# A change to a kernel

A Trainium2 kernel in Tile. Each change is traced through the code before it is run; then its result is given, and at the end why.

## The inputs

From the reference program:

~~~python
D_MODEL = 1024
BATCH = 1
SEQ = 1024
DEPTH = 1
PLE_DIM = 256
D_FF = 2816
CONV_CH = 512
CONV_K = 3
SSM_WIDTH = 512
SSM_GROUP = 16
SSM_GROUPS = SSM_WIDTH // SSM_GROUP
SSM_STATE = 64
ALPHA = (2.0 * DEPTH) ** 0.25
BETA = (8.0 * DEPTH) ** -0.25
LN_EPS = 1e-5
IN_COLS = 3 * CONV_CH + SSM_WIDTH + 2 * D_MODEL
kernel_name = "hybrid_conv_s5_macaron_deepnorm_block"
_first_inputs = setup_inputs
_narrow_inputs = setup_inputs
~~~

The reference program's inputs, by name, type and shape:

~~~text
x: float32 [1, 1024, 1024]
p: float32 [1, 1, 1024, 256]
ffn1_w_in: float32 [1, 1024, 5632]
ffn1_w_out: float32 [1, 2816, 1024]
ln1_g: float32 [1, 1024]
ln1_b: float32 [1, 1024]
mix_w_in: float32 [1, 1024, 4096]
conv_w: float32 [1, 3, 512]
conv_b: float32 [1, 512]
conv_w_out: float32 [1, 512, 1024]
ssm_lam_re: float32 [1, 32, 64]
ssm_lam_im: float32 [1, 32, 64]
ssm_log_step: float32 [1, 32]
ssm_b_re: float32 [1, 32, 64, 16]
ssm_b_im: float32 [1, 32, 64, 16]
ssm_c_re: float32 [1, 32, 16, 64]
ssm_c_im: float32 [1, 32, 16, 64]
ssm_d: float32 [1, 32, 16]
ssm_w_glu: float32 [1, 512, 2048]
mix_w_out: float32 [1, 1024, 1024]
ln2_g: float32 [1, 1024]
ln2_b: float32 [1, 1024]
ffn2_w_in: float32 [1, 1024, 5632]
ffn2_w_out: float32 [1, 2816, 1024]
ln3_g: float32 [1, 1024]
ln3_b: float32 [1, 1024]
ple_w_in: float32 [1, 256, 1024]
ple_w_gate: float32 [1, 1024, 1024]
ln4_g: float32 [1, 1024]
ln4_b: float32 [1, 1024]
~~~

## The kernel

This version passes the check below. Parts that the changes do not touch are left out, as marked.

~~~python
import math
from contextlib import ExitStack
import concourse.bass as bass
import concourse.tile as tile
from concourse import mybir
from concourse.masks import make_identity
F32 = mybir.dt.float32
F32R = mybir.dt.float32r
I32 = mybir.dt.int32
AF = mybir.ActivationFunctionType
ALU = mybir.AluOpType
P = 128
ALPHA = 2.0 ** 0.25
EPS = 1e-5
D = 1024
NT = 8
NK = 8
NFF = 22
MAGIC = 12582912.0
class Block:
    def __init__(self, ctx, tc):
        self.tc, self.nc = tc, tc.nc
        nc = self.nc
        self.bufs = dict(A8=14, Ws=7, Wh=3, Wl=3, H=4, O=4, T=6, E=3, pm=6, pt=2)
        self.sb = ctx.enter_context(tc.tile_pool(name="sb", bufs=1))
        self.ps = ctx.enter_context(tc.tile_pool(name="ps", bufs=1, space=bass.MemoryType.PSUM))
        self.dram = ctx.enter_context(tc.tile_pool(name="dram", bufs=1, space=bass.MemoryType.DRAM))
        self.region = None
        self.ident = self.c("ident", [P, P])
        make_identity(nc, self.ident)
    def open_region(self, name):
        self.close_region()
        self.region = ExitStack()
        self.rp = self.region.enter_context(self.tc.tile_pool(name=name, bufs=1))
    def close_region(self):
        if self.region is not None:
            self.region.close()
        self.region = None
    def r(self, tag, shape, bufs, dt=F32):
        return self.rp.tile(shape, dt, tag=tag, name=tag, bufs=bufs)
    def t(self, tag, shape, dt=F32, name=None):
        return self.sb.tile(shape, dt, tag=tag, name=name or tag, bufs=self.bufs[tag])
    def c(self, name, shape, dt=F32):
        return self.sb.tile(shape, dt, tag=name, name=name, bufs=1)
    def carve(self, tile_):
        used = [0]
        def take(shape, dt=F32):
            n = math.prod(shape[1:])
            v = tile_[0:shape[0], used[0]:used[0] + n]
            used[0] += n
            if dt != F32:
                v = v.bitcast(dt)
            if len(shape) == 3:
                v = v.rearrange("p (a b) -> p a b", b=shape[2])
            elif len(shape) == 4:
                v = v.rearrange("p (a b c) -> p a b c", b=shape[2], c=shape[3])
            return v
        return take
    def pm(self, shape=(P, 512)):
        return self.ps.tile(list(shape), F32, tag="pm", name="pm", bufs=self.bufs["pm"])
    def pt(self, shape=(P, 512)):
        return self.ps.tile(list(shape), F32, tag="pt", name="pt", bufs=self.bufs["pt"])
    def split(self, src, hi, lo, lo_eng=None):
        self.nc.scalar.copy(hi, src)
        (lo_eng or self.nc.vector).tensor_tensor(lo, src, hi.bitcast(F32), ALU.subtract)
    def stage(self, src, after=None):
        st = self.t("Ws", [P, 512])
        if after is not None:
            self.nc.gpsimd.tensor_copy(st[:, 0:1], after)
        self.nc.sync.dma_start(st, src)
        return st
    def split_w(self, st):
        wh, wl = self.t("Wh", [P, 512], F32R), self.t("Wl", [P, 512], F32R)
        self.split(st, wh, wl)
        return wh, wl
    def passes(self, ps, w, x, start):
        for k in range(4):
            sl = slice(k * P, (k + 1) * P)
            for i, (a, b) in enumerate(((0, 0), (0, 1), (1, 0))):
                self.nc.tensor.matmul(ps, w[a][:, sl], x[b](k), start=(start and k == 0 and i == 0),
                                      stop=(k == 3 and i == 2), skip_group_check=not start)
    def project(self, blocks, x, n_b):
        ps = [self.pm(), self.pm()]
        for kb in range(n_b):
            w = self.split_w(self.stage(blocks[kb]))
            for k in range(4):
                sl = slice(k * P, (k + 1) * P)
                for i, (a, b) in enumerate(((0, 0), (0, 1), (1, 0))):
                    for h in range(2):
                        self.nc.tensor.matmul(ps[h], w[a][:, sl], x(kb, h)[b](k),
                                              start=(kb == 0 and k == 0 and i == 0),
                                              stop=(kb == n_b - 1 and k == 3 and i == 2))
        return ps
    def load_row(self, src, hi, lo, after=None):
        for h in range(2):
            sl = slice(h * 512, (h + 1) * 512)
            self.split(self.stage(src[:, sl], after), hi[:, sl], lo[:, sl])
    def out_phase(self, hs, ws, acc, scale, bank, after=None):
        nc = self.nc
        n = len(hs)
        for s in range(NT):
            for dh in range(2):
                ps = bank()
                cols = slice(dh * 512, (dh + 1) * 512)
                for j in range(n):
                    (hh, hl), (wh, wl) = hs[j], ws[j]
                    for i, (a, b) in enumerate(((hh, wh), (hh, wl), (hl, wh))):
                        nc.tensor.matmul(ps, a[:, s * P:(s + 1) * P], b[:, cols],
                                         start=(j == 0 and i == 0), stop=(j == n - 1 and i == 2))
                nc.vector.scalar_tensor_tensor(acc[s][:, cols], ps, scale, acc[s][:, cols],
                                               ALU.mult, ALU.add)
            if after is not None:
                after(s)
    def normalize(self, acc):
        v = self.nc.vector
        def small(name, n, dt=F32):
            return self.sb.tile([P, n], dt, tag=name, name=name, bufs=2)
        st, mv = small("ln_st", 12), small("ln_mv", 2)
        for h in range(2):
            v.bn_stats(st[:, 6 * h:6 * h + 6], acc[:, h * 512:(h + 1) * 512])
        v.bn_aggr(mv, st.rearrange("p (a b) -> p a b", b=6))
        var, hv, y, t = (small(f"ln_{i}", 1) for i in "vhyt")
        v.tensor_scalar(var, mv[:, 1:2], EPS / ALPHA ** 2, None, ALU.add)
        v.tensor_scalar(hv, var, -0.5, None, ALU.mult)
        v.tensor_scalar(t.bitcast(I32), var.bitcast(I32), 1, None, ALU.logical_shift_right)
        v.tensor_scalar(y.bitcast(I32), t.bitcast(I32), -1, 0x5F3759DF, ALU.mult, ALU.add)
        for _ in range(4):
            v.scalar_tensor_tensor(t, y, hv, y, ALU.mult, ALU.mult)
            v.scalar_tensor_tensor(y, t, 1.5, y, ALU.add, ALU.mult)
        v.tensor_scalar(acc, acc, mv[:, 0:1], y, ALU.subtract, ALU.mult)
    def load_gb(self, g, b, name):
        gb = self.c(name, [P, 2, NK])
        self.nc.sync.dma_start(gb[:, 0, :], g)
        self.nc.sync.dma_start(gb[:, 1, :], b)
        return gb
    def features(self, t, gb, half, y):
        nc = self.nc
        ps = self.pt([P, 4, P])
        for k4 in range(4):
            k = half * 4 + k4
            nc.tensor.transpose(ps[:, k4, :], t[:, k * P:(k + 1) * P], self.ident)
        for k4 in range(4):
            k = half * 4 + k4
            nc.scalar.activation(y[:, k4, :], ps[:, k4, :], AF.Identity,
                                 bias=gb[:, 1, k:k + 1], scale=gb[:, 0, k:k + 1])
    def affine(self, acc, g, b):
        gps = self.nc.gpsimd
        for h in range(2):
            sl = slice(h * 512, (h + 1) * 512)
            gb = []
            for v in (g, b):
                tl = self.t("T", [P, 512], name="gb")
                gps.tensor_copy(tl[:, 0:1], acc[0][:, 0:1])
                self.nc.sync.dma_start(tl, v[sl].partition_broadcast(P))
                gb.append(tl)
            for s in range(NT):
                gps.tensor_tensor(acc[s][:, sl], acc[s][:, sl], gb[0], ALU.mult)
                gps.tensor_tensor(acc[s][:, sl], acc[s][:, sl], gb[1], ALU.add)
    def new_op(self, name):
        return self.t("A8", [P, 4, 512], F32R, name=name + "h"), self.t("A8", [P, 4, 512], F32R, name=name + "l")
    @staticmethod
    def op(pair):
        return (lambda k: pair[0][:, k, :]), (lambda k: pair[1][:, k, :])
    def plain_sink(self, blocks, gb):
        def sink(s, t):
            cols = slice((s % 4) * P, (s % 4 + 1) * P)
            for half in range(2):
                y = self.t("T", [P, 4, P])
                self.features(t, gb, half, y)
                hi, lo = blocks[half][s // 4]
                self.split(y, hi[:, :, cols], lo[:, :, cols])
        return sink
    def winograd_sink(self, xs, gb):
        kept = {}
        gps = self.nc.gpsimd
        def put(name, y, s):
            cols = slice((s % 4) * P, (s % 4 + 1) * P)
            hi, lo = xs[name]
            self.split(y, hi[:, :, cols], lo[:, :, cols])
        def sink(s, t):
            if s < 4:
                y = self.t("H", [P, 8, P], name="y")
                kept[s] = y
                for half in range(2):
                    self.features(t, gb, half, y[:, 4 * half:4 * half + 4])
                    put(("11", "21")[half], y[:, 4 * half:4 * half + 4], s)
                return
            b11, b21 = kept[s - 4][:, 0:4], kept[s - 4][:, 4:8]
            b12, b22 = self.t("T", [P, 4, P], name="b12"), self.t("T", [P, 4, P], name="b22")
            t1 = self.t("T", [P, 4, P], name="t1")
            self.features(t, gb, 0, b12)
            gps.tensor_tensor(t1, b12, b11, ALU.subtract)
            put("t1", t1, s)
            self.features(t, gb, 1, b22)
            put("22", b22, s)
            gps.tensor_tensor(b12, b22, b12, ALU.subtract)
            put("t3", b12, s)
            gps.tensor_tensor(t1, b22, t1, ALU.subtract)
            put("t2", t1, s)
            gps.tensor_tensor(t1, b21, t1, ALU.subtract)
            put("t4", t1, s)
        return sink
    def new_xs(self):
        return {n: self.new_op("x" + n) for n in ("11", "21", "t1", "t2", "t3", "22", "t4")}
    def first_operands(self, xT):
        nc = self.nc
        xs = self.new_xs()
        self.open_region("init")
        p = {}
        for n, kh, th in (("11", 0, 0), ("12", 0, 1), ("22", 1, 1), ("21", 1, 0)):
            for j in range(2):
                p[n, j] = self.r("xp", [P, 2, 512], 8)
                nc.sync.dma_start(p[n, j], xT[:, kh, th, 2 * j:2 * j + 2, :])
        def put(n, j, y):
            hi, lo = xs[n]
            self.split(y, hi[:, 2 * j:2 * j + 2], lo[:, 2 * j:2 * j + 2])
        tt = [self.t("H", [P, 2, 512], name="t1") for _ in range(2)]
        for j in range(2):
            put("11", j, p["11", j])
        for j in range(2):
            nc.gpsimd.tensor_tensor(tt[j], p["12", j], p["11", j], ALU.subtract)
            put("t1", j, tt[j])
        for j in range(2):
            nc.vector.tensor_tensor(tt[j], p["22", j], tt[j], ALU.subtract)
            put("t2", j, tt[j])
        for j in range(2):
            nc.gpsimd.tensor_tensor(p["12", j], p["22", j], p["12", j], ALU.subtract)
            put("t3", j, p["12", j])
        for j in range(2):
            put("21", j, p["21", j])
        for j in range(2):
            put("22", j, p["22", j])
        for j in range(2):
            nc.gpsimd.tensor_tensor(tt[j], p["21", j], tt[j], ALU.subtract)
            put("t4", j, tt[j])
        return xs
    def ffn(self, xs, w_in, w_out, acc, after):
        nc = self.nc
        gps, vec = nc.gpsimd, nc.vector
        def products(f):
            a11, a21, a22, a12 = (self.stage(w_in[i][kb]) for i, kb in
                                  ((f, 0), (NFF + f, 0), (NFF + f, 1), (f, 1)))
            b1, b3, b2, b4 = self.pm(), self.pm(), self.pm(), self.pm()
            def prod(ps, a, x, start=True):
                self.passes(ps, self.split_w(a), self.op(xs[x]), start)
            prod(b1, a11, "11")
            u2 = self.t("E", [P, 512], name="u2")
            nc.scalar.copy(u2, b1)
            s = self.t("Ws", [P, 512], name="s")
            gps.tensor_tensor(s, a21, a22, ALU.add)
            prod(b3, s, "t1")
            p5 = self.t("T", [P, 512], name="p5")
            nc.scalar.copy(p5, b3)
            gps.tensor_tensor(s, s, a11, ALU.subtract)
            prod(b2, s, "t2")
            vec.tensor_tensor(u2, b2, u2, ALU.add)
            gps.tensor_tensor(a21, a11, a21, ALU.subtract)
            prod(b4, a21, "t3")
            u3 = self.t("T", [P, 512], name="u3")
            vec.tensor_tensor(u3, b4, u2, ALU.add)
            gps.tensor_tensor(s, a12, s, ALU.subtract)
            prod(b1, a12, "21", start=False)
            g1 = self.t("E", [P, 512], name="g1")
            nc.scalar.activation(g1, b1, AF.Silu)
            prod(b3, s, "22", start=False)
            g2 = self.t("T", [P, 512], name="g2")
            vec.tensor_tensor(g2, b3, u2, ALU.add)
            nc.scalar.activation(g2, g2, AF.Silu)
            prod(b4, a22, "t4", start=False)
            vec.tensor_tensor(u2, b4, u2, ALU.add)
            gps.tensor_tensor(u3, u3, p5, ALU.add)
            vec.tensor_tensor(g1, g1, u2, ALU.mult)
            vec.tensor_tensor(g2, g2, u3, ALU.mult)
            return g1, g2
        def finish(gs):
            hh, hl = self.t("H", [P, D], F32R, name="hh"), self.t("H", [P, D], F32R, name="hl")
            for h in range(2):
                sl = slice(h * 512, (h + 1) * 512)
                self.split(gs[h], hh[:, sl], hl[:, sl])
            return hh, hl
        def load_out(f):
            wh, wl = self.t("O", [P, D], F32R, name="woh"), self.t("O", [P, D], F32R, name="wol")
            self.load_row(w_out[f * P:(f + 1) * P, :], wh, wl)
            return wh, wl
        prev = None
        for c in range(NFF // 2):
            hs, ws = [], []
            for j in range(2):
                f = 2 * c + j
                g = products(f)
                if j == 0 and prev is not None:
                    self.out_phase(*prev, acc, 0.5 / ALPHA, self.pt)
                hs.append(finish(g))
                ws.append(load_out(f))
            prev = (hs, ws)
        self.out_phase(*prev, acc, 0.5 / ALPHA, self.pm, after=after)
    def exp_small(self, out, x, n, tmp):
        nc = self.nc
        v = nc.vector
        xc, k, r, p, ki = (self.r1(f"{tmp}_{i}", [P, n], I32 if i == "ki" else F32)
                           for i in ("xc", "k", "r", "p", "ki"))
        v.tensor_scalar(xc, x, -88.0, 89.0, ALU.max, ALU.min)
        v.tensor_scalar(k, xc, 1.4426950408889634, MAGIC, ALU.mult, ALU.add)
        v.tensor_scalar(k, k, -MAGIC, None, ALU.add)
        v.scalar_tensor_tensor(r, k, -0.693359375, xc, ALU.mult, ALU.add)
        v.scalar_tensor_tensor(r, k, 2.12194440e-4, r, ALU.mult, ALU.add)
        v.tensor_scalar(p, r, 1.0 / 5040, None, ALU.mult)
        for c in (1.0 / 720, 1.0 / 120, 1.0 / 24, 1.0 / 6, 0.5, 1.0):
            v.scalar_tensor_tensor(p, p, c, r, ALU.add, ALU.mult)
        v.tensor_scalar(p, p, 1.0, None, ALU.add)
        v.tensor_scalar(k, k, 127.0, None, ALU.add)
        v.tensor_copy(ki, k)
        v.tensor_scalar(ki, ki, 23, None, ALU.logical_shift_left)
        v.tensor_tensor(out, p, ki.bitcast(F32), ALU.mult)
# ... lines 315 to 352 left out
    def r1(self, name, shape, dt=F32):
        return self.scratch(shape, dt)
    def cmul(self, v, outr, outi, ar, ai, br, bi, t0, t1):
        v.tensor_tensor(outr, ar, br, ALU.mult)
        v.tensor_tensor(t0, ai, bi, ALU.mult)
        v.tensor_tensor(outi, ar, bi, ALU.mult)
        v.tensor_tensor(t1, ai, br, ALU.mult)
        v.tensor_tensor(outr, outr, t0, ALU.subtract)
        v.tensor_tensor(outi, outi, t1, ALU.add)
    def ssm_params(self, prm, dsk):
        nc = self.nc
        v = nc.vector
        G = 16
# ... lines 366 to 413 left out
        v.tensor_tensor(u0, nr, lim, ALU.mult)
        v.tensor_tensor(qi, qi, u0, ALU.subtract)
        v.tensor_tensor(qi, qi, den, ALU.mult)
        self.s_q = (qr, qi)
    def ssm_quarter(self, q, uk, sT, prm):
        nc = self.nc
        gps, vec = nc.gpsimd, nc.vector
        g0 = 4 * q
        gs = slice(g0, g0 + 4)
        pw = [x[:, gs, :] for x in self.s_pw]
        B4 = [P, 4, 8, 16]
        take = self.carve(self.t("E", [P, 512], name="bc"))
        bc = take([P, 4, 64]).rearrange("p a (b c) -> p a b c", c=16)
        nc.sync.dma_start(bc, prm[:, q])
        cc = [bc[:, 2], bc[:, 3]]
        bbt = take([P, 2, 4, 16])
        t0, t1 = self.t("T", [P, 4, 16]), self.t("T", [P, 4, 16])
        self.cmul(gps, bbt[:, 0], bbt[:, 1], bc[:, 0], bc[:, 1],
                  *(x[:, gs].unsqueeze(2).broadcast_to([P, 4, 16]) for x in self.s_q), t0, t1)
        bb = [bbt[:, 0], bbt[:, 1]]
        def outer(dst, x, p0):
            xr, xi = (a.unsqueeze(2).broadcast_to(B4) for a in x)
            pr, pi = (a[:, :, p0:p0 + 8].unsqueeze(3).broadcast_to(B4) for a in pw)
            t0, t1 = self.t("T", B4), self.t("T", B4)
            self.cmul(gps, dst[:, 0], dst[:, 1], pr, pi, xr, xi, t0, t1)
        L = self.r("RR", [P, 2, 4, 8, 16], 3)
        outer(L, bb, 0)
        CP = self.r("RR", [P, 2, 4, 8, 16], 3)
# ... lines 442 to 449 left out
        for ri in range(2):
            gps.memset(bd[ri][0:64, :, 1], 0.0)
            gps.memset(bd[ri][64:128, :, 0], 0.0)
            for h in range(2):
                hp = slice(64 * h, 64 * h + 64)
                nc.scalar.mul(bd[ri][hp, :, h], CP[hp, ri], 1.0 if ri == 0 else -1.0)
        bbd = [self.t("T", [P, 4, 2, 16], name="bbd") for _ in range(2)]
        for ri in range(2):
            gps.memset(bbd[ri], 0.0)
            for h in range(2):
                hp = slice(64 * h, 64 * h + 64)
                nc.scalar.mul(bbd[ri][hp, :, h, :], bb[ri][hp], 1.0 if ri == 0 else -1.0)
                gd = self.dram.tile([8, 16, 240], F32, tag=f"gd{q}", name=f"gd{q}")
        gdv = gd.rearrange("(g h) j r -> (h j) g r", h=2)
        for g2 in range(0, 4, 2):
            gp = self.t("E", [32, 2, 15, 16], name="gp")
            gps.memset(gp[:, :, 0:7, :], 0.0)
            for g in (g2, g2 + 1):
                ps = self.pt([P, 512])[0:32, 0:128]
                lts = [b[:, g].rearrange("p a b -> p (a b)") for b in bbd]
                for ri in range(2):
# ... lines 471 to 478 left out
        Tm = self.r("RS", [P, 8, P], 5)
# ... lines 480 to 483 left out
        z = [self.sb.tile([P, 2, 4, 1], F32, tag="rz", name="rz", bufs=3)]
# ... lines 485 to 488 left out
        while m < P:
# ... lines 490 to 494 left out
            if m < P:
                zn = self.sb.tile([P, 2, 4, 1], F32, tag="rz", name="rz", bufs=3)
                self.cmul(gps, zn[:, 0], zn[:, 1], zr, zi, zr, zi, t0[:, :, 0:1], t1[:, :, 0:1])
                z.append(zn)
        rho = self.t("T", [P, 4, P], name="rho")
        gps.tensor_copy(rho, self.s_rho[:, gs].unsqueeze(2).broadcast_to([P, 4, P]))
        gps.memset(rho[:, :, 0:1], 0.0)
        ub = self.t("O", [P, 8, P], name="ub")
        for h in range(2):
            ps = self.pt([P, 4, P])
            for g in range(4):
                nc.tensor.transpose(ps[:, g, :], uk[:, 4 * h + g].rearrange("p a b -> p (a b)"), self.ident)
            nc.scalar.copy(ub[:, 4 * h:4 * h + 4, :], ps)
        w = []
        for ri in range(2):
            ps = self.pt([P, 4, P])
            for g in range(4):
                for h in range(2):
                    nc.tensor.matmul(ps[64 * h:64 * h + 64, g, :], Bst[:, ri, g, 64 * h:64 * h + 64],
                                     ub[:, 2 * g + h, :], start=True, stop=True)
            w.append(ps)
        e = self.r("RR", [P, 2, 4, P], 3)
# ... lines 517 to 528 left out
        X = self.r("RR", [P, 2, 4, P], 3)
        gps.memset(X[:, :, :, 0:1], 0.0)
        n = P - 1
        ta, tb = self.t("T", [P, 4, P]), self.t("T", [P, 4, P])
        self.cmul(vec, X[:, 0, :, 1:], X[:, 1, :, 1:], vs[:, 0, :, :n], vs[:, 1, :, :n],
                  c[:, :, :n], s[:, :, :n], ta[:, :, :n], tb[:, :, :n])
        sg = self.t("O", [P, 8, 8, 16], name="sg")
        for b in range(2):
            ps = self.pt([P, 2, 256])
            for j in range(2):
                g = 2 * b + j
                for h in range(2):
                    o = ps[:, j, 128 * h:128 * h + 128]
                    nc.tensor.matmul(o, ub[:, 2 * g + h, :], Tm[:, 2 * g + h, :], start=True, stop=False)
                    for ri in range(2):
                        nc.tensor.matmul(o, X[:, ri, g, :], bd[ri][:, g, h].rearrange("p a b -> p (a b)"),
                                         start=False, stop=(ri == 1))
            for j in range(2):
                nc.scalar.activation(
                    sg[:, :, 4 * b + 2 * j:4 * b + 2 * j + 2, :].rearrange("p s g i -> p g s i"),
                    ps[:, j].rearrange("p (g s i) -> p g s i", g=2, s=8), AF.Gelu_apprx_tanh)
        if q < 2:
            st = self.t("A8", [P, 2, D], F32R, name="sT")
            hi, lo = st[:, 0, :], st[:, 1, :]
        else:
            hi, lo = self.t("H", [P, D], F32R, name="sTh"), self.t("H", [P, D], F32R, name="sTl")
        for h in range(2):
            ps = self.pt([P, 4, P])
            for s4 in range(4):
                nc.tensor.transpose(ps[:, s4, :], sg[:, 4 * h + s4].rearrange("p a b -> p (a b)"), self.ident)
            sl = slice(h * 512, (h + 1) * 512)
            pf = ps.rearrange("p a b -> p (a b)")
            self.split(pf, hi[:, sl], lo[:, sl])
        sT.append((hi, lo))
    def mixer(self, xb, a, spill):
# ... lines 564 to 573 left out
        uk = [self.t("H", [P, 8, 8, 16], name=f"uk{i}") for i in range(4)]
        for s in range(NT):
            ps = self.pm()
            cols = slice((s % 4) * P, (s % 4 + 1) * P)
            for k in range(NK):
                w, xx = self.op(wsu[k // 4]), x(k // 4, s // 4)
                for i, (p, q) in enumerate(((0, 0), (0, 1), (1, 0))):
                    nc.tensor.matmul(ps, xx[p](k % 4)[:, cols], w[q](k % 4),
                                     start=(k == 0 and i == 0), stop=(k == NK - 1 and i == 2))
            for q in range(4):
                nc.scalar.copy(uk[q][:, :, 7 - s, :],
                               ps[:, q * P:(q + 1) * P].rearrange("p (g j) -> p g j", j=16))
        self.ssm_params(a["ssm_prm"], a["ssm_dsk"])
        sT, qT, m1d, gs = [], [], [], []
        def conv_tile(ct):
            cc = self.project(a["w_mix"][4 + ct], x, 2)
            v = self.t("O", [P, NT, P], name="v")
            for h in range(2):
                nc.scalar.copy(v[:, 4 * h:4 * h + 4].rearrange("p a b -> p (a b)"), cc[h])
            ch = self.project(a["w_mix"][8 + ct], x, 2)
            for h in range(2):
                vv = v[:, 4 * h:4 * h + 4].rearrange("p a b -> p (a b)")
                nc.vector.tensor_tensor(vv, ch[h], vv, ALU.mult)
            wrap = self.sb.tile([P, 2, P], F32, tag="wrap", name="wrap", bufs=1)
            nc.vector.memset(wrap[:, :, 0:1], 0.0)
            nc.vector.tensor_copy(wrap[:, :, 1:P], v[:, 6:8, 0:P - 1])
            cb = self.project(a["w_mix"][ct], x, 2)
            qt = self.t("A8", [P, 2, D], F32R, name="qT")
            w = [self.cw[:, ct, i:i + 1] for i in range(4)]
            for h in range(2):
                z = self.t("T", [P, 4, P], name="z")
                nc.scalar.activation(z, v[:, 4 * h:4 * h + 4], AF.Identity, bias=w[3], scale=w[2])
                for lag in (1, 2):
                    tap = w[2 - lag]
                    if h == 0:
                        nc.vector.scalar_tensor_tensor(z[:, 0:lag], wrap[:, 2 - lag:2], tap, z[:, 0:lag],
                                                       ALU.mult, ALU.add)
                        nc.vector.scalar_tensor_tensor(z[:, lag:4], v[:, 0:4 - lag], tap, z[:, lag:4],
                                                       ALU.mult, ALU.add)
                    else:
                        nc.vector.scalar_tensor_tensor(z, v[:, 4 - lag:8 - lag], tap, z, ALU.mult, ALU.add)
                zf = z.rearrange("p a b -> p (a b)")
                nc.vector.tensor_tensor(zf, cb[h], zf, ALU.mult)
                self.split(zf, qt[:, 0, halves[h]], qt[:, 1, halves[h]])
            qT.append((qt[:, 0, :], qt[:, 1, :]))
        for ct in range(4):
            conv_tile(ct)
            self.ssm_quarter(ct, uk[ct], sT, a["ssm_bc"])
        for dt in range(8):
            gc = self.project(a["w_mix"][16 + dt], x, 2)
            yc = self.project(a["w_co"][dt], rows(qT), 1)
            md = self.dram.tile([P, D], F32, tag=f"m1_{dt}", name=f"m1_{dt}")
            for h in range(2):
                g = self.t("T", [P, 512], name="gc")
                nc.scalar.activation(g, gc[h], AF.Sigmoid)
                nc.vector.tensor_tensor(g, yc[h], g, ALU.mult)
                nc.sync.dma_start(md[:, halves[h]], g)
            m1d.append(md)
        self.open_region("res2")
        for dt in range(8):
            ps = self.project(a["w_mix"][24 + dt], x, 2)
            g = self.r("acc", [P, D], NT)
            for h in range(2):
                nc.scalar.activation(g[:, halves[h]], ps[h], AF.Sigmoid)
            gs.append(g)
        merged, wout = [], {}
        def out_row(dt, hi, lo):
            self.load_row(a["mix_w_out"][dt * P:(dt + 1) * P, :], hi, lo, after=gs[7][:, 0:1])
            wout[dt] = (hi, lo)
        for dt in range(8):
            ga = self.project(a["w_glu"][dt], rows(sT), 1)
            gb = self.project(a["w_glu"][8 + dt], rows(sT), 1)
            mt = self.t("A8", [P, 2, D], F32R, name="mt")
            for h in range(2):
                m1 = self.stage(m1d[dt][:, halves[h]])
                sg = self.t("T", [P, 512], name="sg")
                nc.scalar.activation(sg, gb[h], AF.Sigmoid)
                nc.vector.tensor_tensor(sg, ga[h], sg, ALU.mult)
                nc.gpsimd.tensor_tensor(sg, sg, gs[dt][:, halves[h]], ALU.mult)
                nc.gpsimd.tensor_tensor(sg, sg, m1, ALU.add)
                self.split(sg, mt[:, 0, halves[h]], mt[:, 1, halves[h]])
            merged.append((mt[:, 0, :], mt[:, 1, :]))
            if dt < 4:
                wt = self.t("A8", [P, 2, D], F32R, name="wt")
                out_row((7, 0, 1, 2)[dt], wt[:, 0, :], wt[:, 1, :])
        acc = []
        for s in range(NT):
            r = self.r("acc", [P, D], NT)
            nc.gpsimd.tensor_copy(r[:, 0:1], merged[s][0][:, 0:1].bitcast(F32))
            nc.sync.dma_start(r, spill[s])
            acc.append(r)
        for tag, dts in (("H", (3, 4)), ("O", (5, 6))):
            for dt in dts:
                out_row(dt, self.t(tag, [P, D], F32R, name="wt"), self.t(tag, [P, D], F32R, name="wt"))
        for chunk in ((7, 0, 1, 2, 3, 4), (5, 6)):
            args = ([merged[i] for i in chunk], [wout[i] for i in chunk], acc, 1.0 / ALPHA, self.pm)
            if chunk[0] == 7:
                self.out_phase(*args)
        return acc, args
    def run(self, a, out):
        nc = self.nc
        xs = self.first_operands(a["xT"])
        self.eye32 = self.c("eye32", [32, 16])
        nc.vector.tensor_tensor(self.eye32, self.ident[0:32, 0:16], self.ident[0:32, 16:32], ALU.add)
        self.cw = self.c("convw", [P, 4, 4])
        nc.sync.dma_start(self.cw, a["convw"])
        gbT = [self.load_gb(a[f"ln{i}_gT"], a[f"ln{i}_bT"], f"gbT{i}") for i in (1, 2, 3)]
        self.open_region("res")
        acc = []
        for s in range(NT):
            r = self.r("acc", [P, D], NT)
            nc.sync.dma_start(r, a["x_tok"][:, s, :])
            acc.append(r)
        def then(acc, make, sink):
            state = {}
            def after(s):
                if s == 0:
                    state["x"] = make()
                    state["sink"] = sink(state["x"])
                self.normalize(acc[s])
                state["sink"](s, acc[s])
            return state, after
        plain = lambda: [[self.new_op("x") for _ in range(2)] for _ in range(2)]
        state, after = then(acc, plain, lambda x: self.plain_sink(x, gbT[0]))
        self.ffn(xs, a["ffn1_w_in"], a["ffn1_w_out"], acc, after)
        self.affine(acc, a["ln1_g"], a["ln1_b"])
        spill = []
        for s in range(NT):
            sp = self.dram.tile([P, D], F32, tag=f"x1_{s}", name=f"x1_{s}")
            nc.sync.dma_start(sp, acc[s])
            spill.append(sp)
        acc, last = self.mixer(state["x"], a, spill)
        state, after = then(acc, self.new_xs, lambda x: self.winograd_sink(x, gbT[1]))
        self.out_phase(*last, after=after)
        self.affine(acc, a["ln2_g"], a["ln2_b"])
        state2, after = then(acc, plain, lambda x: self.plain_sink(x, gbT[2]))
        self.ffn(state["x"], a["ffn2_w_in"], a["ffn2_w_out"], acc, after)
        self.affine(acc, a["ln3_g"], a["ln3_b"])
        xb = state2["x"]
        wg = [[None] * NK for _ in range(2)]
        ops = [self.new_op("wg") for _ in range(2)]
        wp = [self.t("A8", [P, 2, D], F32R, name="wp") for _ in range(2)]
        def load_wg(dh, k, hi, lo):
            self.split(self.stage(a["ple_w_gate"][k * P:(k + 1) * P, dh * 512:(dh + 1) * 512]), hi, lo)
            wg[dh][k] = (hi, lo)
        for k in range(NK):
            load_wg(0, k, ops[k // 4][0][:, k % 4, :], ops[k // 4][1][:, k % 4, :])
        for k in range(2):
            self.load_row(a["ple_w_in"][k * P:(k + 1) * P, :], wp[0][:, k, :], wp[1][:, k, :])
        for k in range(0, NK, 2):
            hi, lo = self.t("H", [P, 2, 512], F32R, name="wgh"), self.t("O", [P, 2, 512], F32R, name="wgl")
            for j in range(2):
                load_wg(1, k + j, hi[:, j, :], lo[:, j, :])
        gb4 = []
        for v in ("ln4_g", "ln4_b"):
            for h in range(2):
                tl = self.t("Ws", [P, 512], name="gb4")
                nc.gpsimd.tensor_copy(tl[:, 0:1], xb[1][1][1][:, 3, 511:512].bitcast(F32))
                nc.sync.dma_start(tl, a[v][h * 512:(h + 1) * 512].partition_broadcast(P))
                gb4.append(tl)
        for s in range(NT):
            cols = slice((s % 4) * P, (s % 4 + 1) * P)
            if s % 2 == 0:
                pp = self.split_w(self.stage(a["pT"][:, s // 2]))
            pcol = lambda k: slice((2 * (s % 2) + k) * P, (2 * (s % 2) + k + 1) * P)
            for dh in range(2):
                sl = slice(dh * 512, (dh + 1) * 512)
# ... lines 741 to 747 left out
                for k in range(2):
                    for i, (p, q) in enumerate(((0, 0), (0, 1), (1, 0))):
                        nc.tensor.matmul(pe, pp[p][:, pcol(k)], wp[q][:, k, sl], start=(k == 0 and i == 0),
                                         stop=(k == 1 and i == 2))
                sg = self.t("T", [P, 512], name="sg")
                nc.scalar.activation(sg, pg, AF.Sigmoid)
                nc.vector.tensor_tensor(sg, pe, sg, ALU.mult)
                nc.vector.scalar_tensor_tensor(acc[s][:, sl], sg, 1.0 / ALPHA, acc[s][:, sl], ALU.mult, ALU.add)
            self.normalize(acc[s])
            for dh in range(2):
                sl = slice(dh * 512, (dh + 1) * 512)
                nc.vector.tensor_tensor(acc[s][:, sl], acc[s][:, sl], gb4[dh], ALU.mult)
                nc.vector.tensor_tensor(acc[s][:, sl], acc[s][:, sl], gb4[2 + dh], ALU.add)
                nc.sync.dma_start(out[:, s, sl], acc[s][:, sl])
        self.close_region()
_LAYOUT = [
    "x_tok", "xT", "pT", "ffn1_w_in", "ffn1_w_out", "w_mix", "w_su", "convw", "w_co", "ssm_prm", "ssm_bc", "ssm_dsk",
    "w_glu", "mix_w_out", "ffn2_w_in", "ffn2_w_out", "ple_w_in", "ple_w_gate",
    "ln1_g", "ln1_b", "ln2_g", "ln2_b", "ln3_g", "ln3_b", "ln4_g", "ln4_b",
    "ln1_gT", "ln1_bT", "ln2_gT", "ln2_bT", "ln3_gT", "ln3_bT",
]
def lay_out(np, i):
    def blocks(w):
        k, n = w.shape
        return w.reshape(k // 512, 4, P, n // P, P).transpose(3, 0, 2, 1, 4).reshape(n // P, k // 512, P, 512)
# ... lines 773 to 803 left out
def kernel(**inputs):
# ... lines 805 to 809 left out
    aps = {n: nc.dram_tensor(f"in_{n}", v.shape, mybir.dt.from_np(v.dtype), kind="ExternalInput").ap()
           for n, v in data.items()}
    out = nc.dram_tensor("out_0", (P, NT, D), F32, kind="ExternalOutput").ap()
# ... lines 813 to 817 left out
~~~

## The check

Each version is built for the chip and then run in the instruction-level simulator with its race detector on. The run must end, and the outputs must be finite and agree with the reference within bounds. A version can fail by a data race, a semaphore race, a deadlock, NaN or inf, wrong values, a read of memory that it has not written, or a refusal by the build. The simulator fills memory that was never written with NaN and refuses most reads of bytes that still belong to an earlier tile. Tile gives a tile its slot at its first write; tiles of one tag take their slots in the order in which the code first writes them, while other ready work may be reordered; a deadlock over slots is found when the kernel is built. The race detector takes semaphore waits and drains, with what follows from them, as order. Queue order serves between TensorE's matmuls and transposes, except in the row-tile case below; on another engine it does not order a compute instruction's write after an earlier compute instruction's read, whatever the distance. It also counts as data races, when nothing orders them, two engines on one PSUM bank and 32-partition quadrant, reads included; two matmuls from different row tiles of one tiling mode into one bank and quadrant; and two Pool instructions in which different Q7 cores both read or both write the same 16 partitions, the cores being counted from each operand's start partition. A wait on an engine's compute instruction covers its earlier compute instructions. Most reads of SBUF or PSUM bytes last written under another tensor's name are refused, padding included.

## Change 1, to the kernel above

~~~diff
--- before.py
+++ after.py
@@ -124,10 +124,11 @@
         v.tensor_scalar(hv, var, -0.5, None, ALU.mult)
         v.tensor_scalar(t.bitcast(I32), var.bitcast(I32), 1, None, ALU.logical_shift_right)
         v.tensor_scalar(y.bitcast(I32), t.bitcast(I32), -1, 0x5F3759DF, ALU.mult, ALU.add)
-        for _ in range(4):
+        for _ in range(3):
             v.scalar_tensor_tensor(t, y, hv, y, ALU.mult, ALU.mult)
             v.scalar_tensor_tensor(y, t, 1.5, y, ALU.add, ALU.mult)
-        v.tensor_scalar(acc, acc, mv[:, 0:1], y, ALU.subtract, ALU.mult)
+        v.scalar_tensor_tensor(t, mv[:, 0:1], -1.0, y, ALU.mult, ALU.mult)
+        self.nc.scalar.activation(acc, acc, AF.Identity, bias=t, scale=y)
     def load_gb(self, g, b, name):
         gb = self.c(name, [P, 2, NK])
         self.nc.sync.dma_start(gb[:, 0, :], g)
@@ -168,7 +169,7 @@
                 y = self.t("T", [P, 4, P])
                 self.features(t, gb, half, y)
                 hi, lo = blocks[half][s // 4]
-                self.split(y, hi[:, :, cols], lo[:, :, cols])
+                self.split(y, hi[:, :, cols], lo[:, :, cols], self.nc.gpsimd)
         return sink
     def winograd_sink(self, xs, gb):
         kept = {}
@@ -202,44 +203,52 @@
         return sink
     def new_xs(self):
         return {n: self.new_op("x" + n) for n in ("11", "21", "t1", "t2", "t3", "22", "t4")}
-    def first_operands(self, xT):
+    def first_operands(self, xT, w_in):
         nc = self.nc
         xs = self.new_xs()
         self.open_region("init")
-        p = {}
-        for n, kh, th in (("11", 0, 0), ("12", 0, 1), ("22", 1, 1), ("21", 1, 0)):
+        p, w = {}, {}
+        for item in ("11", (0, 0), "21", (0, 1), "12", (NFF, 0), (NFF, 1), "22"):
+            if isinstance(item, tuple):
+                w[item] = self.stage(w_in[item[0]][item[1]])
+                continue
+            kh, th = int(item[0]) - 1, int(item[1]) - 1
             for j in range(2):
-                p[n, j] = self.r("xp", [P, 2, 512], 8)
-                nc.sync.dma_start(p[n, j], xT[:, kh, th, 2 * j:2 * j + 2, :])
+                p[item, j] = self.r("xp", [P, 2, 512], 8)
+                nc.sync.dma_start(p[item, j], xT[:, kh, th, 2 * j:2 * j + 2, :])
         def put(n, j, y):
             hi, lo = xs[n]
             self.split(y, hi[:, 2 * j:2 * j + 2], lo[:, 2 * j:2 * j + 2])
         tt = [self.t("H", [P, 2, 512], name="t1") for _ in range(2)]
+        eng = (nc.vector, nc.gpsimd)
         for j in range(2):
             put("11", j, p["11", j])
         for j in range(2):
-            nc.gpsimd.tensor_tensor(tt[j], p["12", j], p["11", j], ALU.subtract)
+            put("21", j, p["21", j])
+        for j in range(2):
+            eng[j].tensor_tensor(tt[j], p["12", j], p["11", j], ALU.subtract)
             put("t1", j, tt[j])
         for j in range(2):
-            nc.vector.tensor_tensor(tt[j], p["22", j], tt[j], ALU.subtract)
+            eng[j].tensor_tensor(tt[j], p["22", j], tt[j], ALU.subtract)
             put("t2", j, tt[j])
         for j in range(2):
-            nc.gpsimd.tensor_tensor(p["12", j], p["22", j], p["12", j], ALU.subtract)
+            eng[j].tensor_tensor(p["12", j], p["22", j], p["12", j], ALU.subtract)
             put("t3", j, p["12", j])
-        for j in range(2):
-            put("21", j, p["21", j])
         for j in range(2):
             put("22", j, p["22", j])
         for j in range(2):
-            nc.gpsimd.tensor_tensor(tt[j], p["21", j], tt[j], ALU.subtract)
+            eng[j].tensor_tensor(tt[j], p["21", j], tt[j], ALU.subtract)
             put("t4", j, tt[j])
-        return xs
-    def ffn(self, xs, w_in, w_out, acc, after):
+        return xs, [w[0, 0], w[NFF, 0], w[NFF, 1], w[0, 1]]
+    def ffn(self, xs, w_in, w_out, acc, before_out, after, staged=None):
         nc = self.nc
         gps, vec = nc.gpsimd, nc.vector
         def products(f):
-            a11, a21, a22, a12 = (self.stage(w_in[i][kb]) for i, kb in
-                                  ((f, 0), (NFF + f, 0), (NFF + f, 1), (f, 1)))
+            if f == 0 and staged is not None:
+                a11, a21, a22, a12 = staged
+            else:
+                a11, a21, a22, a12 = (self.stage(w_in[i][kb]) for i, kb in
+                                      ((f, 0), (NFF + f, 0), (NFF + f, 1), (f, 1)))
             b1, b3, b2, b4 = self.pm(), self.pm(), self.pm(), self.pm()
             def prod(ps, a, x, start=True):
                 self.passes(ps, self.split_w(a), self.op(xs[x]), start)
@@ -292,6 +301,8 @@
                     self.out_phase(*prev, acc, 0.5 / ALPHA, self.pt)
                 hs.append(finish(g))
                 ws.append(load_out(f))
+                if f == 0:
+                    acc = before_out()
             prev = (hs, ws)
         self.out_phase(*prev, acc, 0.5 / ALPHA, self.pm, after=after)
     def exp_small(self, out, x, n, tmp):
@@ -422,7 +433,10 @@
         gs = slice(g0, g0 + 4)
         pw = [x[:, gs, :] for x in self.s_pw]
         B4 = [P, 4, 8, 16]
-        take = self.carve(self.t("E", [P, 512], name="bc"))
+        et = self.t("E", [P, 512], name="bc")
+        if q:
+            gps.tensor_copy(et[:, 0:1], self.last_Tm[:, 0, 0:1])
+        take = self.carve(et)
         bc = take([P, 4, 64]).rearrange("p a (b c) -> p a b c", c=16)
         nc.sync.dma_start(bc, prm[:, q])
         cc = [bc[:, 2], bc[:, 3]]
@@ -499,6 +513,7 @@
         rho = self.t("T", [P, 4, P], name="rho")
         gps.tensor_copy(rho, self.s_rho[:, gs].unsqueeze(2).broadcast_to([P, 4, P]))
         gps.memset(rho[:, :, 0:1], 0.0)
+        self.last_Tm = Tm
         ub = self.t("O", [P, 8, P], name="ub")
         for h in range(2):
             ps = self.pt([P, 4, P])
@@ -532,7 +547,7 @@
         ta, tb = self.t("T", [P, 4, P]), self.t("T", [P, 4, P])
         self.cmul(vec, X[:, 0, :, 1:], X[:, 1, :, 1:], vs[:, 0, :, :n], vs[:, 1, :, :n],
                   c[:, :, :n], s[:, :, :n], ta[:, :, :n], tb[:, :, :n])
-        sg = self.t("O", [P, 8, 8, 16], name="sg")
+        sg = self.t("H", [P, 8, 8, 16], name="sg")
         for b in range(2):
             ps = self.pt([P, 2, 256])
             for j in range(2):
@@ -551,7 +566,7 @@
             st = self.t("A8", [P, 2, D], F32R, name="sT")
             hi, lo = st[:, 0, :], st[:, 1, :]
         else:
-            hi, lo = self.t("H", [P, D], F32R, name="sTh"), self.t("H", [P, D], F32R, name="sTl")
+            hi, lo = self.t("O", [P, D], F32R, name="sTh"), self.t("O", [P, D], F32R, name="sTl")
         for h in range(2):
             ps = self.pt([P, 4, P])
             for s4 in range(4):
@@ -587,7 +602,7 @@
         sT, qT, m1d, gs = [], [], [], []
         def conv_tile(ct):
             cc = self.project(a["w_mix"][4 + ct], x, 2)
-            v = self.t("O", [P, NT, P], name="v")
+            v = self.t("H", [P, NT, P], name="v")
             for h in range(2):
                 nc.scalar.copy(v[:, 4 * h:4 * h + 4].rearrange("p a b -> p (a b)"), cc[h])
             ch = self.project(a["w_mix"][8 + ct], x, 2)
@@ -655,35 +670,38 @@
             merged.append((mt[:, 0, :], mt[:, 1, :]))
             if dt < 4:
                 wt = self.t("A8", [P, 2, D], F32R, name="wt")
-                out_row((7, 0, 1, 2)[dt], wt[:, 0, :], wt[:, 1, :])
+                out_row((6, 0, 1, 2)[dt], wt[:, 0, :], wt[:, 1, :])
         acc = []
         for s in range(NT):
             r = self.r("acc", [P, D], NT)
             nc.gpsimd.tensor_copy(r[:, 0:1], merged[s][0][:, 0:1].bitcast(F32))
             nc.sync.dma_start(r, spill[s])
             acc.append(r)
-        for tag, dts in (("H", (3, 4)), ("O", (5, 6))):
+        for tag, dts in (("H", (3, 7)), ("O", (4, 5))):
             for dt in dts:
                 out_row(dt, self.t(tag, [P, D], F32R, name="wt"), self.t(tag, [P, D], F32R, name="wt"))
-        for chunk in ((7, 0, 1, 2, 3, 4), (5, 6)):
+        for chunk in ((6, 0, 1, 2, 3, 7), (4, 5)):
             args = ([merged[i] for i in chunk], [wout[i] for i in chunk], acc, 1.0 / ALPHA, self.pm)
-            if chunk[0] == 7:
+            if len(chunk) == 6:
                 self.out_phase(*args)
         return acc, args
     def run(self, a, out):
         nc = self.nc
-        xs = self.first_operands(a["xT"])
-        self.eye32 = self.c("eye32", [32, 16])
-        nc.vector.tensor_tensor(self.eye32, self.ident[0:32, 0:16], self.ident[0:32, 16:32], ALU.add)
-        self.cw = self.c("convw", [P, 4, 4])
-        nc.sync.dma_start(self.cw, a["convw"])
-        gbT = [self.load_gb(a[f"ln{i}_gT"], a[f"ln{i}_bT"], f"gbT{i}") for i in (1, 2, 3)]
-        self.open_region("res")
-        acc = []
-        for s in range(NT):
-            r = self.r("acc", [P, D], NT)
-            nc.sync.dma_start(r, a["x_tok"][:, s, :])
-            acc.append(r)
+        xs, staged = self.first_operands(a["xT"], a["ffn1_w_in"])
+        gbT, acc = [], []
+        def start():
+            self.open_region("res")
+            for s in range(NT):
+                r = self.r("acc", [P, D], NT)
+                nc.sync.dma_start(r, a["x_tok"][:, s, :])
+                acc.append(r)
+            self.eye32 = self.c("eye32", [32, 16])
+            nc.vector.tensor_tensor(self.eye32, self.ident[0:32, 0:16], self.ident[0:32, 16:32], ALU.add)
+            self.cw = self.c("convw", [P, 4, 4])
+            nc.sync.dma_start(self.cw, a["convw"])
+            for i in (1, 2, 3):
+                gbT.append(self.load_gb(a[f"ln{i}_gT"], a[f"ln{i}_bT"], f"gbT{i}"))
+            return acc
         def then(acc, make, sink):
             state = {}
             def after(s):
@@ -695,20 +713,22 @@
             return state, after
         plain = lambda: [[self.new_op("x") for _ in range(2)] for _ in range(2)]
         state, after = then(acc, plain, lambda x: self.plain_sink(x, gbT[0]))
-        self.ffn(xs, a["ffn1_w_in"], a["ffn1_w_out"], acc, after)
+        self.ffn(xs, a["ffn1_w_in"], a["ffn1_w_out"], acc, start, after, staged)
         self.affine(acc, a["ln1_g"], a["ln1_b"])
         spill = []
         for s in range(NT):
             sp = self.dram.tile([P, D], F32, tag=f"x1_{s}", name=f"x1_{s}")
             nc.sync.dma_start(sp, acc[s])
             spill.append(sp)
-        acc, last = self.mixer(state["x"], a, spill)
-        state, after = then(acc, self.new_xs, lambda x: self.winograd_sink(x, gbT[1]))
+        acc2, last = self.mixer(state["x"], a, spill)
+        state, after = then(acc2, self.new_xs, lambda x: self.winograd_sink(x, gbT[1]))
         self.out_phase(*last, after=after)
-        self.affine(acc, a["ln2_g"], a["ln2_b"])
-        state2, after = then(acc, plain, lambda x: self.plain_sink(x, gbT[2]))
-        self.ffn(state["x"], a["ffn2_w_in"], a["ffn2_w_out"], acc, after)
-        self.affine(acc, a["ln3_g"], a["ln3_b"])
+        state2, after = then(acc2, plain, lambda x: self.plain_sink(x, gbT[2]))
+        def residual():
+            self.affine(acc2, a["ln2_g"], a["ln2_b"])
+            return acc2
+        self.ffn(state["x"], a["ffn2_w_in"], a["ffn2_w_out"], acc2, residual, after)
+        self.affine(acc2, a["ln3_g"], a["ln3_b"])
         xb = state2["x"]
         wg = [[None] * NK for _ in range(2)]
         ops = [self.new_op("wg") for _ in range(2)]
@@ -752,13 +772,13 @@
                 sg = self.t("T", [P, 512], name="sg")
                 nc.scalar.activation(sg, pg, AF.Sigmoid)
                 nc.vector.tensor_tensor(sg, pe, sg, ALU.mult)
-                nc.vector.scalar_tensor_tensor(acc[s][:, sl], sg, 1.0 / ALPHA, acc[s][:, sl], ALU.mult, ALU.add)
-            self.normalize(acc[s])
+                nc.vector.scalar_tensor_tensor(acc2[s][:, sl], sg, 1.0 / ALPHA, acc2[s][:, sl], ALU.mult, ALU.add)
+            self.normalize(acc2[s])
             for dh in range(2):
                 sl = slice(dh * 512, (dh + 1) * 512)
-                nc.vector.tensor_tensor(acc[s][:, sl], acc[s][:, sl], gb4[dh], ALU.mult)
-                nc.vector.tensor_tensor(acc[s][:, sl], acc[s][:, sl], gb4[2 + dh], ALU.add)
-                nc.sync.dma_start(out[:, s, sl], acc[s][:, sl])
+                nc.vector.tensor_tensor(acc2[s][:, sl], acc2[s][:, sl], gb4[dh], ALU.mult)
+                nc.vector.tensor_tensor(acc2[s][:, sl], acc2[s][:, sl], gb4[2 + dh], ALU.add)
+                nc.sync.dma_start(out[:, s, sl], acc2[s][:, sl])
         self.close_region()
 _LAYOUT = [
     "x_tok", "xT", "pT", "ffn1_w_in", "ffn1_w_out", "w_mix", "w_su", "convw", "w_co", "ssm_prm", "ssm_bc", "ssm_dsk",
~~~

### Trace

1. Hunks in order.
- `normalize`: three Newton trips; the last line becomes a [P,1] product in `t` and a ScalarE Identity over `acc` with bias `t`, scale `y`.
- `plain_sink`: the low part moves to GpSimd.
- `first_operands(xT, w_in)`: four Ws stages mixed among eight `xp` loads; operand order and engines change (tag H for `tt`).
- `ffn`: `staged`, `before_out`; `acc` is rebound after f = 0.
- `ssm_quarter`: a GpSimd copy into the E tile from `self.last_Tm`; `last_Tm` is set after `rho`; `sg` goes from O to H; `sTh`/`sTl` go from H to O.
- `conv_tile`: `v` goes from O to H.
- `mixer` tail: output rows 6, 0, 1, 2 in A8, 3 and 7 in H, 4 and 5 in O; chunks follow.
- `run`: `start`, `residual`, `acc2`.

2. `normalize`. Does losing a trip hurt? The magic start is within about 3.5%; each trip squares the relative error times 1.5: about 1.8e-3, 5e-6, 4e-11. Three trips reach fp32. `t` = -mean·y and `acc`·y + `t` equals the former (acc - mean)·y. The Trainium skill states that an ACTIVATE takes scale and bias as [128,1] pointer operands and applies them as one fused multiply-add; `features` uses the same form. `t` is written by VectorE and read by ScalarE, an ordering Tile generates. No fault.

3. `plain_sink`. GpSimd reads `y` (tag T) and `hi`, writes `lo` (A8); all are SBUF tiles, `ps` having been evacuated by `features`. GpSimd cannot touch PSUM, and none is an operand here. Start partitions are all 0, so each Q7 core keeps its own 16 partitions. `split` already takes a `lo_eng`.

4. `first_operands`. Names used: "11", "21", "12", "22", each with j = 0, 1: eight `xp` tiles for 8 slots. Keys `w[0,0]`, `w[NFF,0]`, `w[NFF,1]`, `w[0,1]` are returned as a11, a21, a22, a12, matching `(f,0), (NFF+f,0), (NFF+f,1), (f,1)`. Values by hand: t1 = 12-11; t2 = 22-t1; "12" becomes 22-12 after t1 has read it; t4 = 21-t2. Same as before. Ws: 4 staged, `s` is the fifth, `load_row` takes two more: 7 of 7. H: two `tt`, then `hh`, `hl`: 4 of 4. All fits.

5. `ffn` and `start`. `close_region` now comes after f = 0 is coded; the `xp` readers all lie before it in the code. `acc` is first read by `out_phase(*prev, ...)` at c = 1, after `before_out()` ran at c = 0. The list `acc` in `run` is filled in place, so the closure of `then` sees the eight tiles; `gbT[0]` is looked up in a lambda called at s = 0 of the last phase. `residual` runs `affine` on `acc2` after the winograd sink has read it and before the first `out_phase` adds to it. Names are bound in time.

6. `ssm_quarter`, E tile. For q = 0 no copy; for q = 1 the copy reads `Tm` of quarter 0, column 0 of block 0, which the matmul with `Tm[:, 2 * g + h, :]` also reads, so it has a writer (in left-out lines). The copy sits before the next quarter's RS tile. E order is et0, gp, gp, et1: et1 takes et0's slot, whose `bb` and `cc` readers are earlier in the code. Column 0 is overwritten by the `bc` load, ordered by Tile. It closes.

7. `conv_tile`, `v` in H. The slot count is `H=4`. Printed before the loop: `uk = [self.t("H", [P, 8, 8, 16], name=f"uk{i}") for i in range(4)]`, and every s writes all four: `nc.scalar.copy(uk[q][:, :, 7 - s, :], ...)`. So all four H slots hold uk0 to uk3. Their printed reader is `nc.tensor.transpose(ps[:, g, :], uk[:, 4 * h + g]...)` inside `ssm_quarter(ct, uk[ct], ...)`. The loop is `conv_tile(ct)` then `self.ssm_quarter(ct, uk[ct], ...)`. At ct = 0, `v` is the fifth H tile and is first written by `nc.scalar.copy(v[:, 4 * h:...], cc[h])`; it must wait until uk0 is released, that is until quarter 0's transposes, coded later, are done.

8. Can those transposes run ahead of `v`? Other ready work may be reordered, so code position alone does not decide. Tested by what they need:
- Their PSUM tile has tag `pt` (2 slots). In quarter 0 the `pt` tiles of the `gp` loop are first written before it: two values of g2, two of g each, so four `pt` tiles come ahead in that tag.
- Those four are written by matmuls using `lts` from `bbd`, which is `self.t("T", [P, 4, 2, 16], name="bbd")`.
- Tag T is also used in `conv_tile(0)`: `z = self.t("T", [P, 4, P], name="z")`, for h = 0 and 1. Those are coded ahead of quarter 0's `t0`, `t1`, and `bbd`, so they must get their first write first.
- `z` is first written by `nc.scalar.activation(z, v[:, 4 * h:4 * h + 4], ...)`, which reads `v`.
So: `v` waits for uk0; uk0's transposes wait for the earlier `pt` tiles; those wait for `bbd`; `bbd` waits behind `z` in tag T; `z` waits for `v`. The cycle is closed.

9. Is there a way out? T has 6 slots, but a spare slot does not let `bbd` go ahead of `z` in its tag. The `pt` order gives no gap either. PSUM adds a second tightness: cc, ch and cb take 2 `pm` banks each, 6 of 6, so nothing there drains while `v` lacks a slot. Could another H tile release? There are only the four uk tiles; `hh`/`hl` of ffn1 have already given way to them, and uk1 to uk3 are read in still later quarters. Left-out lines 442-449 and 471-494 lie within quarter 0 and cannot remove uk0's printed later readers. Before the change `v` was in O, apart from the uk tiles, so the loop could start.

10. The remaining moves. `sg` in H is coded after the uk transposes of its own quarter and would find that slot or `v`'s. `sTh`/`sTl` of quarters 2 and 3 hold four O slots to the GLU, and by then quarter 3's `ub` is dead after the Tm matmuls. Rows 3, 7 in H and 4, 5 in O: the O pair waits for `sT` to be read by the last GLU product. Chunk one (6, 0, 1, 2, 3, 7) needs only A8 and H rows, chunk two the O rows; each of 0 to 7 appears once. These close.

11. Weighing. Arithmetic, names, and the reordered region hold. The slot cycle of step 8 involves no timing: it holds on every schedule that keeps the first-write order of H, pt and T, and it is met when the kernel is built, before any value is computed. The forecast is a deadlock over slots, with the wait of `v` in `conv_tile(0)` at its centre.

Verdict before the run: it deadlocks (chance of passing: 5 in 100).

### Result

The version deadlocked.

~~~text
DeadlockException: Deadlock detected!
Tile wrap_6601 (needed by I-6602, InstMemset from kernel.py::613) is waiting for a slot of tag 'wrap' (without tag= or offset=, a tile's tag is its name) of pool 'sb' (bufs=1); all of that tag's slots are held by wrap_6078.
Tile gp_6240 (needed by I-6241, InstMemset from kernel.py::480) is waiting for a slot of tag 'E' of pool 'sb' (bufs=3); all of that tag's slots are held by bc_6160, gp_6223, prm_5827.
Tile v_6011 (needed by I-6012, InstTensorCopy from kernel.py::607) is waiting for a slot of tag 'H' of pool 'sb' (bufs=4); all of that tag's slots are held by uk0_5590, uk1_5591, uk2_5592, uk3_5593.
Tile pm_6472 (needed by I-6480, InstMatmult from kernel.py::90) is waiting for a slot of tag 'pm' (without tag= or offset=, a tile's tag is its name) of pool 'ps' (bufs=6); all of that tag's slots are held by pm_5949, pm_5950, pm_6014, pm_6015, pm_6081, pm_6082.
Tile Wh_6571 (needed by I-6573, InstTensorCopy from kernel.py::64) is waiting for a slot of tag 'Wh' (without tag= or offset=, a tile's tag is its name) of pool 'sb' (bufs=3); all of that tag's slots are held by Wh_6476, Wh_6506, Wh_6541.
Tile Ws_7130 (needed by I-7131, InstDMACopy from kernel.py::70) is waiting for a slot of tag 'Ws' (without tag= or offset=, a tile's tag is its name) of pool 'sb' (bufs=7); all of that tag's slots are held by Ws_6569, Ws_6606, Ws_6636, Ws_6998, Ws_7028, Ws_7063, Ws_7093.
If the tiles on a line above must be live at the same time, raise bufs= for their tag or give some of them another tag.
  line 833, in kernel: with tile.TileContext(nc) as tc, ExitStack() as ctx:
~~~

## Trying a fix

Step 7 found it, with step 8 closing the cycle: `v_6011` needs an `H` slot at line 607, while `uk0_5590` to `uk3_5593` hold all four. The line giving `v` tag `H` set it off; `O` needs no `uk` tile released before `conv_tile(0)` runs.

~~~diff
--- before.py
+++ after.py
@@ -603,5 +603,5 @@
         def conv_tile(ct):
             cc = self.project(a["w_mix"][4 + ct], x, 2)
-            v = self.t("H", [P, NT, P], name="v")
+            v = self.t("O", [P, NT, P], name="v")
             for h in range(2):
                 nc.scalar.copy(v[:, 4 * h:4 * h + 4].rearrange("p a b -> p (a b)"), cc[h])
~~~

With `v` in `O`, the convolution runs before its quarter, and `sg` finds the `H` slot of that quarter's `uk` free. The new risk is `O`: in the last quarter two `sT` tiles, `v` and `ub` make four of four; `sTh` and `sTl` then replace `v` and `ub`, whose readers come earlier. Left-out lines using `O`, or a hidden fault in the new E copy, remain possible, but a pass is likely. Chance of passing: 83 in 100.

The patched version passed the check.

The run confirms that returning `v` to `O` removes the deadlock, and that no second fault lay behind it for the check; the patched version was not run on a chip. The patch cures the fault. It gives up the move of `v` to `H` alone. The moves of `sg`, `sTh` and `sTl` stay, passing together with the rest, none tested singly.

## Why change 1 failed

The rule is the check's: tiles of one tag are first written in code order, so a free slot elsewhere cannot let a later tile pass an earlier one of its tag. The message names neither T nor `pt`, so the account of what held the `uk` reader back is inferred; it does show quarter 0 with `gp_6240` still waiting, coded ahead of the transposes of `uk0`. In the earlier passing kernel `v` was in O, so its first write waited on no `uk` slot.

On a chip. The build stops while the instructions are being ordered, so no program exists and nothing reaches a chip.

The trace in hindsight. Steps 7 and 8 decided it. The message and the passing run, with only the tag of `v` put back, bear out step 7; the way through T and `pt` in step 8 fits them but is not shown by either.

Step 6 leaves a tile out of "E order is et0, gp, gp, et1": the message shows `prm_5827` holding an E slot beside `bc_6160` and `gp_6223`, so prm comes first. With three slots, "et1 takes et0's slot" does not follow.

Step 8's "written by matmuls using `lts`" rests on left-out lines; only `lts` itself is printed. Step 10's closures of the moved rows could not be settled by the first build, which stopped earlier; the patched version passed with those rows as the change placed them.

To carry over. When a tile moves to another tag, list who holds that tag's slots at its first write, then check whether at least one holder can be released: its last readers must not need, by data or through any tag's slots and first-write order, something that depends on the moved tile.
